# A change to a kernel

A Trainium2 kernel in Tile. Each change is traced through the code before it is run; then its result is given, and at the end why.

## The inputs

From the reference program:

~~~python
D_MODEL = 1024
BATCH = 1
SEQ = 512
DEPTH = 2
N_A = DEPTH // 2
N_B = DEPTH - N_A
PLE_DIM = 256
N_HEADS = 16
HEAD_DIM = 64
ROPE_DIM = 32
QK_DIM = HEAD_DIM + ROPE_DIM
Q_LORA = 384
KV_LORA = 256
MIX_WIDTH = N_HEADS * HEAD_DIM
MLA_IN = Q_LORA + KV_LORA + ROPE_DIM + MIX_WIDTH
SB_IN = 2 * MIX_WIDTH
ROPE_THETA = 10000.0
Q_BLOCK = 128
EPS = 1e-6
kernel_name = "yoco_mla_stickbreaking_hybrid"
_drawn_inputs = setup_inputs
def setup_inputs(seed: int = 0) -> dict:
    key = jax.random.key(seed)
    ks = jax.random.split(key, 24)
    def w(k, shape, fan_in):
        return jax.random.normal(k, shape, jnp.float32) * (fan_in ** -0.5)
    def gain(k, shape):
        return 1.0 + 0.02 * jax.random.normal(k, shape, jnp.float32)
    x = jax.random.normal(ks[0], (BATCH, SEQ, D_MODEL), jnp.float32)
    p = jax.random.normal(ks[1], (DEPTH, BATCH, SEQ, PLE_DIM), jnp.float32)
    offs = jax.random.randint(ks[2], (BATCH, 1), 0, 1024, dtype=jnp.int32)
    positions = offs + jnp.arange(SEQ, dtype=jnp.int32)[None, :]
    return {
        "x": x,
        "p": p,
        "positions": positions,
        "mla_ln_g": gain(ks[3], (N_A, D_MODEL)),
        "mla_w_in": w(ks[4], (N_A, D_MODEL, MLA_IN), D_MODEL),
        "mla_q_norm_g": gain(ks[5], (N_A, Q_LORA)),
        "mla_kv_norm_g": gain(ks[6], (N_A, KV_LORA)),
        "mla_w_q_up": w(ks[7], (N_A, Q_LORA, N_HEADS * QK_DIM), Q_LORA),
        "mla_w_kv_up": w(ks[8], (N_A, KV_LORA, N_HEADS * 2 * HEAD_DIM), KV_LORA),
        "mla_q_head_g": gain(ks[9], (N_A, QK_DIM)),
        "mla_k_head_g": gain(ks[10], (N_A, QK_DIM)),
        "mla_w_out": w(ks[11], (N_A, MIX_WIDTH, D_MODEL), MIX_WIDTH),
        "kv_ln_g": gain(ks[12], (D_MODEL,)),
        "w_kv_shared": w(ks[13], (D_MODEL, 2 * MIX_WIDTH), D_MODEL),
        "sb_ln_g": gain(ks[14], (N_B, D_MODEL)),
        "sb_w_in": w(ks[15], (N_B, D_MODEL, SB_IN), D_MODEL),
        "sb_w_out": w(ks[16], (N_B, MIX_WIDTH, D_MODEL), MIX_WIDTH),
        "ple_w_proj": w(ks[17], (DEPTH, PLE_DIM, D_MODEL), PLE_DIM),
        "ple_w_gate": w(ks[18], (DEPTH, D_MODEL, D_MODEL), D_MODEL),
    }
def setup_inputs(seed=0):
    import zlib
    import numpy as np
    out = dict(_drawn_inputs(seed))
    spreads = {}
    factors = {'mla_ln_g': 8.0,
     'mla_q_norm_g': 8.0,
     'mla_kv_norm_g': 8.0,
     'mla_q_head_g': 8.0,
     'mla_k_head_g': 8.0,
     'kv_ln_g': 8.0,
     'sb_ln_g': 8.0}
    for name, (base, spread) in spreads.items():
        noise = np.random.default_rng([zlib.crc32(name.encode()), seed]).standard_normal(out[name].shape)
        drawn = base * np.exp(spread * noise) if base else spread * noise
        out[name] = __import__('jax').numpy.asarray(drawn.astype(out[name].dtype))
    for name, factor in factors.items():
        out[name] = (out[name] * factor).astype(out[name].dtype)
    return out
~~~

## The kernel

This version passes the check below. Parts that the changes do not touch are left out, as marked.

~~~python
from contextlib import contextmanager
import concourse.bass as bass
from concourse import mybir
from concourse.masks import make_identity
F32 = mybir.dt.float32
F32R = mybir.dt.float32r
BF16 = mybir.dt.bfloat16
I32 = mybir.dt.int32
AF = mybir.ActivationFunctionType
ALU = mybir.AluOpType
AX = mybir.AxisListType
PSUM = bass.MemoryType.PSUM
DRAM = bass.MemoryType.DRAM
P = 128
S = 512
D = 1024
NK = D // P
NT = S // P
NH = 16
HD = 64
RD = 32
QK = HD + RD
QL = 384
KL = 256
GH = 4
NG = NH // GH
EPS = 1e-6
NEG = -1.0e30
NCOL = 29
C_LN, C_QN, C_KVN, C_KVLN, C_SBLN = 0, 8, 11, 13, 21
INV_FREQ = [1.0, 0.5623413324356079, 0.3162277638912201, 0.17782793939113617, 0.10000000149011612,
            0.05623412877321243, 0.03162277862429619, 0.017782794311642647, 0.009999999776482582,
            0.005623413249850273, 0.003162277862429619, 0.0017782794311642647, 0.0010000000474974513,
            0.000562341301701963, 0.0003162277862429619, 0.00017782794020604342]
PTC = 11 * P
WARM = 10
MLA_LEAD = (4, 4, 2)
SB_LEAD = 1
MLA_PRIO = (50, 50, 50, 50)
SB_PRIO = (0, 100, 0, 100)
MLA_FILL = (0, 100)
SB_FILL = (0, 300)
GATES = (4, 1, 1, 2, 0)
HALVES = (0, 0, 2, 6)
EMBEDS = (0, 8, 9)
SPREAD = "gst"
SPREAD_PLE = "gstt"
def _two_pi_parts():
    import math
    rest = 2.0 * math.pi
    parts = []
    for _ in range(2):
        e = math.floor(math.log2(abs(rest)))
        q = 2.0 ** (e - 11)
        c = round(rest / q) * q
        parts.append(c)
        rest -= c
    parts.append(rest)
    return parts
def f32(ap):
    return ap.bitcast(F32)
def trunk_kernel(tc, A):
    from contextlib import ExitStack
    with ExitStack() as ctx:
        Trunk(ctx, tc, A).run()
class Trunk:
    def __init__(self, ctx, tc, A):
        self.tc, self.nc, self.A = tc, tc.nc, A
        self.cp = ctx.enter_context(tc.tile_pool(name="cp", bufs=1))
        self.sp = ctx.enter_context(tc.tile_pool(name="sp", bufs=1))
        self.pp = ctx.enter_context(tc.tile_pool(name="pp", bufs=1, space=PSUM))
        self.dp = ctx.enter_context(tc.tile_pool(name="dp", bufs=1, space=DRAM))
        self.n = 0
    BUFS = {"A": 8, "B": 10, "qk": 8, "hat": 6, "gate": 8, "v": 2, "f": 6, "e": 12, "ws": 3, "wh": 2, "wl": 2, "R": 1,
            "sm": 16, "smg": 3, "g": 2, "s": 2, "t": 3, "o": 1}
    def t(self, shape, dt, tag):
        self.n += 1
        return self.sp.tile(shape, dt, tag=tag, name=f"{tag}{self.n}", bufs=self.BUFS[tag])
    def ps(self, shape, tag):
        self.n += 1
        return self.pp.tile(shape, F32, tag=tag, name=f"{tag}{self.n}", bufs=self.BUFS[tag])
    @contextmanager
    def pri(self, d):
        self.tc.cur_priority += d
        yield
        self.tc.cur_priority -= d
    def gps(self, shape):
        tag = self.cyc[0]
        self.cyc = self.cyc[1:] + tag
        return self.ps(shape, tag)
    def const(self, shape, dt, name):
        return self.cp.tile(shape, dt, tag=name, name=name)
    def mm3(self, ps, wh, wl, xh, xl, first, last):
        mm = self.nc.tensor.matmul
        mm(ps, lhsT=wh, rhs=xh, start=first, stop=False)
        mm(ps, lhsT=wh, rhs=xl, start=False, stop=False)
        mm(ps, lhsT=wl, rhs=xh, start=False, stop=last)
    def split_w(self, src, shape, lo_engine=None):
        nc = self.nc
        lo_engine = lo_engine or self.lo_engine
        wh = self.t(shape, F32R, "wh")
        wl = self.t(shape, F32R, "wl")
        nc.scalar.copy(out=wh, in_=src)
        lo_engine.tensor_tensor(out=wl, in0=src, in1=f32(wh), op=ALU.subtract)
        return wh, wl
    def load_w(self, src, shape):
        ws = self.t(shape, F32, "ws")
        self.nc.sync.dma_start(out=ws, in_=src)
        return ws
    def split_act(self, src, tag, scale=None, lo_engine=None):
        nc = self.nc
        if tag == "A":
            pair = self.t([P, 2, S], F32R, tag)
            hi, lo = pair[:, 0], pair[:, 1]
        else:
            hi, lo = [self.t([P, S], F32R, x) for x in ((tag, tag) if isinstance(tag, str) else tag)]
        if scale is None:
            nc.scalar.copy(out=hi, in_=src)
            (lo_engine or nc.vector).tensor_tensor(out=lo, in0=src, in1=f32(hi), op=ALU.subtract)
        else:
            nc.scalar.activation(hi, src, AF.Copy, scale=scale)
            nc.vector.scalar_tensor_tensor(out=lo, in0=src, scalar=scale, in1=f32(hi), op0=ALU.mult, op1=ALU.subtract)
        return hi, lo
    def gemm(self, w_dram, acts, evac, first=None):
        for m in range(w_dram.shape[0]):
            self.gemm_chunk(w_dram[m], m, acts, evac, k0=first(m) if first else 0)
    def gemm_chunk(self, *args, **kw):
        for _ in self.gemm_gen(*args, **kw):
            pass
    def gemm_gen(self, w_dram, m, acts, evac, gain=None, k0=0, k1=NK, parts=1):
        nc = self.nc
        nk = k1 - k0
        with self.pri(-self.wp):
            ws = self.load_w(w_dram[:, k0:k1], [P, nk, P])
            lo_engine = None
            if gain is not None:
                nc.gpsimd.tensor_tensor(out=ws, in0=ws, in1=gain.unsqueeze(2).to_broadcast((P, nk, P)), op=ALU.mult)
                lo_engine = self.sb_lo
            wh, wl = self.split_w(ws, [P, nk, P], lo_engine)
        w = S // parts
        for i in range(parts):
            cs = slice(i * w, (i + 1) * w)
            ps = self.gps([P, w])
            for k in range(nk):
                xh, xl = acts[k0 + k]
                with self.pri(self.mp):
                    self.mm3(ps, wh[:, k], wl[:, k], xh[:, cs], xl[:, cs], k == 0, k == nk - 1)
                if k == NK // 2 - 1 and k < nk - 1:
                    yield
            with self.pri(-self.wp):
                evac(m, ps, cs) if parts > 1 else evac(m, ps)
    def row_of(self, col):
        nc = self.nc
        ps = self.ps([P, S], "o")
        for t in range(NT):
            nc.tensor.transpose(ps[:, t * P:(t + 1) * P], col[:, t:t + 1].to_broadcast((P, P)), self.ident)
        r = self.t([P, S], F32, "R")
        nc.scalar.copy(out=r, in_=ps)
        return r
    def setup(self):
        nc, A = self.nc, self.A
        self.maskb = self.const([P, S], BF16, "maskb")
        nc.vector.memset(self.maskb, 0.0)
        idle = self.maskb[:, 0:S - P]
        wps = self.ps([P, S - P], "t")
        nc.scalar.activation(self.const([P, 1], F32, "tbl"), idle[:, 0:1], AF.Square)
        for _ in range(WARM):
            nc.tensor.matmul(wps, lhsT=idle[:, 0:P], rhs=idle, start=True, stop=True)
        self.ident = self.const([P, P], F32, "ident")
        make_identity(nc, self.ident)
        self.ones = self.const([P, P], F32, "ones")
        nc.vector.memset(self.ones, 1.0)
        self.mhalf = self.const([P, 1], F32, "mhalf")
        nc.vector.memset(self.mhalf, -0.5)
        self.mask = self.const([P, S], BF16, "mask")
        nc.gpsimd.memset(self.mask, 0.0)
        nc.gpsimd.affine_select(out=self.mask[:, S - P:S], in_=self.mask[:, S - P:S], pattern=[[-1, P]],
                                compare_op=ALU.is_ge, fill=NEG, base=0, channel_multiplier=1)
        nc.gpsimd.affine_select(out=self.maskb[:, S - P:S], in_=self.maskb[:, S - P:S], pattern=[[-1, P]],
                                compare_op=ALU.not_equal, fill=1.0, base=0, channel_multiplier=1)
        self.maskp = self.const([P, 3 * P], BF16, "maskp")
        nc.vector.memset(self.maskp, 0.0)
        for c in (1, 2):
            d = self.maskp[:, c * P:(c + 1) * P]
            nc.gpsimd.affine_select(out=d, in_=d, pattern=[[-1, P]], compare_op=ALU.not_equal, fill=1.0, base=0,
                                    channel_multiplier=1)
        self.pt = []
# ... lines 188 to 194 left out
    def load_small(self):
        nc, A = self.nc, self.A
        self.hg = self.const([QK, 2], F32, "hg")
        nc.sync.dma_start(out=self.hg, in_=A["head_cols"])
        self.grow = self.const([P, 2 * RD], F32, "grow")
        nc.sync.dma_start(out=self.grow, in_=A["rope_gains"].to_broadcast((P, 2 * RD)))
        self.pos = self.const([P, NT], I32, "pos")
        nc.sync.dma_start(out=self.pos, in_=A["positions"])
    def rope_tables(self):
        nc = self.nc
        v = nc.vector
        H = RD // 2
# ... lines 207 to 244 left out
    def rope(self, out, x, ct, st):
        nc = self.nc
        H = RD // 2
        t1 = self.t(list(x.shape), F32, "f")
        if len(x.shape) == 4:
            ct, st = [a.unsqueeze(2).to_broadcast(x.shape) for a in (ct, st)]
        lo, hi = [(slice(None),) * (len(x.shape) - 1) + (q,) for q in (slice(0, H), slice(H, RD))]
        nc.gpsimd.tensor_tensor(out=t1[lo], in0=x[hi], in1=st[lo], op=ALU.mult)
        nc.gpsimd.tensor_tensor(out=t1[hi], in0=x[lo], in1=st[hi], op=ALU.mult)
        nc.gpsimd.tensor_tensor(out=out, in0=x, in1=ct, op=ALU.mult)
        nc.gpsimd.tensor_tensor(out=out, in0=out, in1=t1, op=ALU.add)
    def mla_in(self):
        nc, A = self.nc, self.A
        gc = self.const([P, NCOL], F32, "gc")
        self.gc = gc
        MC = (QL + KL) // P
# ... lines 261 to 265 left out
        def square(k):
            if k == 0:
                nc.scalar.activation(sqx, xss[k], AF.Square)
            else:
                sq = self.t([P, S], F32, "f")
                nc.scalar.activation(sq, xss[k], AF.Square)
                nc.gpsimd.tensor_tensor(out=sqx, in0=sqx, in1=sq, op=ALU.add)
# ... lines 273 to 343 left out
    def k_rope(self):
        nc, v = self.nc, self.nc.vector
        t0, krc = self.krw
        ws = self.load_w(self.A["w_r"], [P, NK, RD])
# ... lines 348 to 371 left out
        self.rope(self.krot, kr, *self.tabs[1])
    def gate_raw(self, R, tag):
        def evac(m, ps):
            g = self.t([P, S], F32, tag)
            self.nc.vector.tensor_tensor(out=g, in0=ps, in1=R, op=ALU.mult)
            self.gates[m] = g
        return evac
    def silu(self, m):
        nc = self.nc
        sg = self.t([P, S], F32, "f")
        nc.scalar.activation(sg, self.gates[m], AF.Sigmoid)
        nc.gpsimd.tensor_tensor(out=self.gates[m], in0=self.gates[m], in1=sg, op=ALU.mult)
    def gated(self, m):
        o = self.outs[m]
        e = self.nc.gpsimd if m < NK - 1 else self.nc.vector
        e.tensor_tensor(out=o, in0=o, in1=self.gates[m], op=ALU.mult)
        self.og[m] = self.split_act(o, "A")
    def mla_group(self, g, res):
        nc, A, v = self.nc, self.A, self.nc.vector
# ... lines 391 to 422 left out
        V = self.t([P, NT, GH, 2 * HD], F32R, "v")
# ... lines 424 to 442 left out
        v.tensor_tensor(out=r4(fb), in0=r4(rk), in1=b4(self.sx), op=ALU.mult)
        eng = v if g < NG - 1 else nc.gpsimd
        for i, k in enumerate(kn):
            hs = slice(2 * i, 2 * i + 2)
            eng.tensor_tensor(out=k[:, :, :, 0:HD], in0=k[:, :, :, 0:HD],
                            in1=r4(fa)[:, :, hs].unsqueeze(3).to_broadcast((P, NT, 2, HD)), op=ALU.mult)
            eng.tensor_tensor(out=k[:, :, :, HD:QK], in0=self.krot.unsqueeze(2).to_broadcast((P, NT, 2, RD)),
                            in1=r4(fb)[:, :, hs].unsqueeze(3).to_broadcast((P, NT, 2, RD)), op=ALU.mult)
        res[:] = [qn, kn, sm, V]
    def v_evac(self, V, ps, scale):
        nc = self.nc
        hi, lo, src = V[:, :, 0:HD], V[:, :, HD:2 * HD], ps
        nc.scalar.activation(hi, src, AF.Copy, scale=scale)
        nc.vector.scalar_tensor_tensor(out=lo, in0=src, scalar=scale, in1=f32(hi), op0=ALU.mult, op1=ALU.subtract)
    def head_t(self, src, hh, scale):
        nc = self.nc
        ps = self.ps([QK, S], "t")
        for t in range(NT):
            nc.tensor.transpose(ps[:, t * P:(t + 1) * P], src[hh // 2][:, t, hh % 2], self.ident)
        hi = self.t([QK, S], F32R, "qk")
        lo = self.t([QK, S], F32R, "qk")
        if scale is None:
            nc.scalar.copy(out=hi, in_=ps)
            nc.vector.tensor_tensor(out=lo, in0=ps, in1=f32(hi), op=ALU.subtract)
        else:
            nc.scalar.activation(hi, ps, AF.Copy, scale=scale)
            nc.vector.scalar_tensor_tensor(out=lo, in0=ps, scalar=scale, in1=f32(hi), op0=ALU.mult, op1=ALU.subtract)
        return hi, lo
    def pt_evac(self, h, u, e, e0=None):
        nc = self.nc
        pt = self.pt[h % 2]
        if u == 0:
            blocks = [(e, c) for c in (2, 0, 1)] if e0 is None else [(e0, 0), (e, 0), (e, 1)]
        else:
            blocks = [(e, c) for c in (1, 0, 2, 3)[:u + 2]]
        ps = self.ps([P, len(blocks), P], "t")
        for i, (src, c) in enumerate(blocks):
            nc.tensor.transpose(ps[:, i], src[:, c * P:(c + 1) * P], self.ident)
        if u == 0:
            views = [x[:, 0:3 * P].rearrange("p (i q) -> p i q", q=P) for x in pt]
        else:
            views = [x[:, 3 * P:PTC].rearrange("p (i q) -> p i q", q=2 * P)[:, 0:u + 2, (u - 1) * P:u * P] for x in pt]
        nc.scalar.copy(out=views[0], in_=ps)
        nc.vector.tensor_tensor(out=views[1], in0=ps, in1=f32(views[0]), op=ALU.subtract)
    def av(self, h, V):
        nc = self.nc
        pt = self.pt[h % 2]
        hh = h % GH
        ps = self.ps([P, S], "o")
        for c in range(NT):
            q0 = (0, 1, 2, 2)[c] * P
            for i, x in enumerate(pt):
                if c == 0:
                    rhs = x[:, 0:10 * P].rearrange("p (i q) -> p i q", q=5 * P)[:, :, 0:2 * P]
                else:
                    rhs = x[:, (2, 7, 9)[c - 1] * P:(5, 9, 11)[c - 1] * P]
                nc.tensor.matmul(ps[:, q0:S], lhsT=V[:, c, hh], rhs=rhs,
                                 start=(c == 0 and i == 0), stop=(c == NT - 1 and i == 1))
        main, rest = (slice(0, HD), slice(HD, P)) if h % 2 == 0 else (slice(HD, P), slice(0, HD))
        if h % 2 == 0:
            self.outs[h // 2] = self.t([P, S], F32, self.out_tag)
        tmp = self.outs[h // 2]
        nc.scalar.copy(out=tmp[main], in_=ps[rest])
        nc.vector.tensor_tensor(out=tmp[main], in0=ps[main], in1=tmp[main], op=ALU.add)
    def mla_prep(self, h, qn, kn, sm, V):
        hh = h % GH
        return self.head_t(qn, hh, self.hs) + self.head_t(kn, hh, None) + (sm, V)
    def mla_front(self, h, j, qh, ql, kh, kl, sm, V):
        nc, v = self.nc, self.nc.vector
# ... lines 512 to 514 left out
        ps = self.ps([P, S], "s")
        self.mm3(ps[:, 0:nn], qh[:, js], ql[:, js], kh[:, 0:nn], kl[:, 0:nn], True, True)
        e = self.t([P, S], F32, "e")
        st = self.t([P, 4], F32, "sm")
        v.tensor_tensor_reduce(out=e[:, 0:n], in0=ps[:, 0:n], in1=self.mask[:, S - n:S], scale=1.0, scalar=-3.0e38,
                               op0=ALU.add, op1=ALU.max, accum_out=st[:, 0:1])
        i = j * GH + h % GH
        v.tensor_scalar(out=st[:, 1:2], in0=st[:, 0:1], scalar1=sm[:, 1, i:i + 1], scalar2=None, op0=ALU.mult)
        nc.scalar.activation(e[:, 0:n], e[:, 0:n], AF.Exp, bias=st[:, 1:2], scale=sm[:, 2, i:i + 1],
                             accum_out=st[:, 2:3])
        v.reciprocal(out=st[:, 3:4], in_=st[:, 2:3])
        if j >= (2 if h < NH // 2 else 0):
            nc.gpsimd.tensor_scalar(out=e[:, 0:n], in0=e[:, 0:n], scalar1=st[:, 3:4], scalar2=1.0,
                                    op0=ALU.mult, op1=ALU.mult)
        else:
            v.tensor_scalar(out=e[:, 0:n], in0=e[:, 0:n], scalar1=st[:, 3:4], scalar2=None, op0=ALU.mult)
        return e
    def sb_group(self, g, res):
        nc, A, v = self.nc, self.A, self.nc.vector
        ks, qs = {}, {}
        def evac(to, tag):
            def f(m, ps):
                r = self.t([P, S], F32, "f")
                v.tensor_tensor(out=r, in0=ps, in1=self.R2, op=ALU.mult)
                to[m] = self.split_act(r, tag)
            return f
        gkv = self.gc[:, C_KVLN:C_KVLN + NK]
        gsb = self.gc[:, C_SBLN:C_SBLN + NK]
        V = self.t([P, NT, GH, 2 * HD], F32R, "v")
        halves = []
        for i in range(2):
            src = self.load_w(A["w_v"][g, i], [P, NK // 2, GH * HD])
            gk = self.gc[:, C_KVLN + i * 4:C_KVLN + i * 4 + 4].unsqueeze(2).to_broadcast((P, 4, GH * HD))
            nc.gpsimd.tensor_tensor(out=src, in0=src, in1=gk, op=ALU.mult)
            halves.append(self.split_w(src, [P, 4, GH * HD], self.sb_lo))
        for t in range(NT):
            ts = slice(t * P, (t + 1) * P)
            ps = self.gps([P, GH, HD])
            for k in range(NK):
                xh, xl = self.x2[k]
                wh, wl = halves[k // 4]
                with self.pri(self.mp):
                    self.mm3(ps, xh[:, ts], xl[:, ts], wh[:, k % 4], wl[:, k % 4], k == 0, k == NK - 1)
            self.v_evac(V[:, t], ps, self.r2[:, t:t + 1])
            yield
        for m in (2 * g, 2 * g + 1):
            yield from self.gemm_gen(A["w_k"][m], m, self.x2, evac(ks, "B"), gkv)
            yield
        for m in (2 * g, 2 * g + 1):
            yield from self.gemm_gen(A["w_sq"][m], m, self.x2, evac(qs, "qk"), gsb)
            yield
        res[:] = [qs, ks, V]
    def sb_scores(self, u, qs, ks):
        nc = self.nc
        ps = [self.ps([P, S], "s") for _ in range(2)]
        parts = [(1, 0, 2), (0, 2, 2)] if u == 0 else [(u + 1, 0, u + 2)]
        terms = [(qs[0], ks[0]), (qs[0], ks[1]), (qs[1], ks[0])]
        for j, c0, nb in parts:
            for i, (q, k) in enumerate(terms):
                for hh in range(2):
                    rows = slice(hh * HD, (hh + 1) * HD)
                    nc.tensor.matmul(ps[hh][:, c0 * P:(c0 + nb) * P], lhsT=q[rows, j * P:(j + 1) * P],
                                     rhs=k[rows, 0:nb * P], start=i == 0, stop=i == 2, tile_position=(hh * HD, 0))
        return ps
    def sb_front(self, u, ps):
        nc, v = self.nc, self.nc.vector
        n = (3, 3, 4)[u] * P
        mask = self.maskp if u == 0 else self.maskb[:, S - n:S]
        oms, bs = [[self.t([P, S + 8], F32, "e") for _ in range(2)] for _ in range(2)]
        for om, p in zip(oms, ps):
            nc.scalar.activation(om[:, 0:n], p[:, 0:n], AF.Sigmoid, scale=-(HD ** -0.5))
            v.memset(om[:, n:n + 1], 0.0)
            if u == 0:
                v.memset(om[:, 2 * P - 1:2 * P], 0.0)
        for b, p in zip(bs, ps):
            nc.scalar.activation(b[:, 0:n], p[:, 0:n], AF.Sigmoid, scale=HD ** -0.5)
            if u == 0:
                v.memset(b[:, 2 * P - 1:2 * P], 0.0)
        for om, b in zip(oms, bs):
            x = om[:, 0:n][:, ::-1]
            v.tensor_tensor_scan(out=x, data0=x, data1=mask[:, ::-1], initial=0.0, op0=ALU.mult, op1=ALU.max)
            nc.gpsimd.tensor_tensor(out=b[:, 0:n], in0=b[:, 0:n], in1=om[:, 1:n + 1], op=ALU.mult)
        return bs
    def sb_layer(self, windows, pair, lead, off):
        hp = self.tc.high_priority
        NU = 3
        GS = NU * GH // 2
        bs = {}
        for i in range(NU * NH // 2 + lead):
            if i < NU * NH // 2:
                m, u = divmod(i, NU)
                g = i // GS
                qs, ks, V = self.groups[g]
                with hp(offset=off[1]):
                    bs[i] = self.sb_front(u, self.sb_scores(u, qs[m], ks[m]))
                n, gen = windows[g]
                for _ in range(n * (i % GS + 1) // GS - n * (i % GS) // GS):
                    next(gen, None)
                if i % GS == GS - 1:
                    for _ in gen:
                        pass
            b = i - lead
            if b >= 0:
                m, u = divmod(b, NU)
                e = bs.pop(b)
                with hp(offset=off[2]):
                    for hh in range(2):
                        self.pt_evac(2 * m + hh, u, e[hh])
                if u == NU - 1:
                    with hp(offset=off[3]):
                        for hh in range(2):
                            self.av(2 * m + hh, self.groups[m // 2][2])
                    pair(m)
    def pp_gemm(self, i):
        nc, A = self.nc, self.A
        pacts = []
        ps = self.load_w(A["pT"][i], [P, 2, S])
        for k in range(2):
            pacts.append(self.split_act(ps[:, k], "B"))
        self.ppt = [None] * NK
        for half in range(2):
            if half:
                big = self.t([P, NK // 2, S], F32, "v")
            wh, wl = self.split_w(self.load_w(A["w_pp"][i, half], [P, 4, 2, P]), [P, 4, 2, P])
            for mc in range(4):
                ps = self.gps([P, S])
                for k in range(2):
                    xh, xl = pacts[k]
                    self.mm3(ps, wh[:, mc, k], wl[:, mc, k], xh, xl, k == 0, k == 1)
                o = self.t([P, S], F32, "B") if half == 0 else big[:, mc]
                nc.scalar.copy(out=o, in_=ps)
                self.ppt[half * 4 + mc] = o
                if mc % 2:
                    yield
    def out_half(self, m, w_out, resid, tag):
        nc = self.nc
        def evac(m, ps):
            xs = self.t([P, S], F32, "f")
            nc.sync.dma_start(out=xs, in_=resid[m])
            self.part[m] = self.t([P, S], F32, tag)
            nc.vector.tensor_tensor(out=self.part[m], in0=ps, in1=xs, op=ALU.add)
        self.gemm_chunk(w_out[m], m, self.og, evac, k0=0, k1=NK // 2)
    def out_ple(self, i, w_out, resid, w_gate, finish, last_parts):
        nc, A, v = self.nc, self.A, self.nc.vector
        x1 = [None] * NK
        big = self.t([P, NK // 2, S], F32, "v")
        full = [big[:, m] if m < NK // 2 else self.t([P, S + 8], F32, "e")[:, 0:S] for m in range(NK)]
        def evac(m, ps):
            src = self.part.get(m)
            if src is None:
                src = self.t([P, S], F32, "f")
                nc.sync.dma_start(out=src, in_=resid[m])
            v.tensor_tensor(out=full[m], in0=ps, in1=src, op=ALU.add)
            x1[m] = self.split_act(full[m], ("qk", "gate"))
        self.lo_engine = v
        self.gemm(w_out, self.og, evac, lambda m: NK // 2 if m in self.part else 0)
        def evac2(m, ps, cs=slice(0, S)):
            g = self.t([P, S], F32, "f")[:, cs]
            nc.scalar.activation(g, ps, AF.Sigmoid)
            e = v if m == NK - 1 else nc.gpsimd
            e.tensor_tensor(out=g, in0=g, in1=self.ppt[m][:, cs], op=ALU.mult)
            v.tensor_tensor(out=g, in0=g, in1=full[m][:, cs], op=ALU.add)
            finish(m, g, cs)
        for m in range(NK):
            self.gemm_chunk(w_gate[m], m, x1, evac2, parts=last_parts if m == NK - 1 else 1)
    def layer(self, windows, prep, front, pair, prep_lead, lead, av_lag, off):
        hp = self.tc.high_priority
        heads, es = {}, {}
        NS = NH * NT
        GS = GH * NT
        done = [0] * NG
        for i in range(-prep_lead, NS + lead + av_lag):
# ... lines 687 to 709 left out
            if 0 <= c < NS and c % NT == NT - 1:
# ... lines 711 to 713 left out
                if h % 2:
                    pair(h // 2)
    def chain(self, *parts):
        for p in parts:
            if callable(p):
                p()
                yield
            else:
                yield from p
                yield
    def run(self):
        nc, A, v = self.nc, self.A, self.nc.vector
        self.lo_engine = nc.vector
        self.cyc = "g"
        self.wp, self.mp = 0, 0
# ... lines 729 to 733 left out
        self.groups = [[] for _ in range(NG)]
        self.out_tag = "f"
        self.part = {}
        def half(m):
            self.out_half(m, A["w_o"][0], self.xres, "gate" if m < NK // 2 else "hat")
        def gate1(m, act):
            yield from self.gemm_gen(A["w_g"][m], m, self.xacts, self.gate_raw(self.R1, "gate"))
            if act:
                self.silu(m)
        def silus():
            for m in range(GATES[0], NK):
                self.silu(m)
        grp = lambda g: self.mla_group(g, self.groups[g])
        self.k_rope()
        self.cyc = SPREAD
        for _ in grp(0):
# ... lines 750 to 753 left out
        windows = []
        self.ppg = self.pp_gemm(0)
        m0 = GATES[0]
        for w in range(NG):
# ... lines 758 to 761 left out
            for m in range(m0, m0 + GATES[w + 1]):
                parts.append(gate1(m, False))
                n += 2
            if m0 < NK and m0 + GATES[w + 1] == NK:
                parts.append(silus)
                n += 1
            m0 += GATES[w + 1]
            for m in range(sum(HALVES[:w]), sum(HALVES[:w + 1])):
                parts.append(lambda m=m: half(m))
                n += 1
            if w == NG - 1:
                pg = lambda: next(self.ppg, None)
                for x in EMBEDS:
                    parts.insert(x, pg)
                    n += 1
            windows.append((n, self.chain(*parts)))
        self.cyc = "g"
        self.wp, self.mp = MLA_FILL
        self.lo_engine = nc.gpsimd
        self.layer(windows, self.mla_prep, self.mla_front, self.gated, *MLA_LEAD, MLA_PRIO)
        self.cyc = SPREAD_PLE
        self.wp, self.mp = 0, 0
        for _ in self.ppg:
            pass
        x2d = self.dp.tile([NK, P, S], F32, tag="x2d", name="x2d")
        self.x2 = [None] * NK
        sqx = self.t([P, S], F32, "f")
        def fin0(m, x, cs):
            nc.sync.dma_start(out=x2d[m], in_=x)
            self.x2[m] = self.split_act(x, "A")
            if m == 0:
                nc.scalar.activation(sqx, x, AF.Square)
            else:
                sq = self.t([P, S], F32, "f")
                nc.scalar.activation(sq, x, AF.Square)
                nc.gpsimd.tensor_tensor(out=sqx, in0=sqx, in1=sq, op=ALU.add)
        self.out_ple(0, A["w_o"][0], self.xres, A["w_pg"][0], fin0, 1)
        sps = self.ps([P, NT], "o")
        for t in range(NT):
            nc.tensor.matmul(sps[:, t:t + 1], lhsT=sqx[:, t * P:(t + 1) * P], rhs=self.ones[:, 0:1],
                             start=True, stop=True)
        r2 = self.const([P, NT], F32, "r2")
        v.tensor_scalar(out=r2, in0=sps, scalar1=1.0 / D, scalar2=EPS, op0=ALU.mult, op1=ALU.add)
        nc.gpsimd.tensor_tensor(out=r2, in0=r2, in1=self.mhalf.to_broadcast((P, NT)), op=ALU.pow)
        self.r2 = r2
        self.R2 = self.row_of(r2)
        self.gates, self.outs, self.og = [[None] * NK for _ in range(3)]
        self.groups = [[] for _ in range(NG)]
        self.out_tag = "gate"
        gsb = self.gc[:, C_SBLN:C_SBLN + NK]
        def gate2(m):
            yield from self.gemm_gen(A["w_sg"][m], m, self.x2, self.gate_raw(self.R2, "f"), gsb)
            self.silu(m)
            if m in ready:
                self.gated(m)
        ready = set()
        def pair2(m):
            ready.add(m)
            if self.gates[m] is not None:
                self.gated(m)
        grp = lambda g: self.sb_group(g, self.groups[g])
        self.cyc = SPREAD
        for _ in grp(0):
            pass
        self.cyc = "g"
        windows = [(12, grp(1)),
                   (14, self.chain(grp(2), gate2(0))),
                   (16, self.chain(grp(3), gate2(1), gate2(2))),
                   (10, self.chain(*[gate2(m) for m in range(3, NK)]))]
        self.part = {}
        self.wp, self.mp = SB_FILL
        self.sb_layer(windows, pair2, SB_LEAD, SB_PRIO)
        self.cyc = SPREAD_PLE
        self.wp, self.mp = 0, 0
        for _ in self.pp_gemm(1):
            pass
        def fin1(m, x, cs):
            nc.sync.dma_start(out=A["out"][m][:, cs], in_=x)
        self.out_ple(1, A["w_o"][1], x2d, A["w_pg"][1], fin1, 2)
def pack(inp):
    import numpy as np
    f = {k: np.asarray(v) for k, v in inp.items()}
    c = np.ascontiguousarray
    def wst(w):
        k, m = w.shape
        return c(w.reshape(k // P, P, m // P, P).transpose(2, 1, 0, 3))
    def cols(g):
        return g.reshape(-1, P).T
    o = {}
    o["xT"] = c(np.concatenate([f["x"][0].T.reshape(NK, P, S), f["mla_ln_g"][0].reshape(NK, P, 1)], axis=2))
# ... lines 852 to 855 left out
    o["head_cols"] = c(np.stack([f["mla_q_head_g"][0], f["mla_k_head_g"][0]], axis=1))
    o["rope_gains"] = c(np.concatenate([f["mla_q_head_g"][0][HD:], f["mla_k_head_g"][0][HD:]])[None])
    w = f["mla_w_in"][0]
    o["w_c"] = c(w[:, :QL + KL]).reshape(NK, P, QL + KL)
    o["w_r"] = c(w[:, QL + KL:QL + KL + RD].reshape(NK, P, RD).transpose(1, 0, 2))
    o["w_g"] = wst(w[:, QL + KL + RD:])
    o["w_q"] = c(f["mla_w_q_up"][0].reshape(3, P, NG, GH * QK).transpose(2, 1, 0, 3))
    kv = f["mla_w_kv_up"][0].reshape(2, P, NG, GH, 2, HD).transpose(2, 1, 0, 4, 3, 5)
    o["w_kv"] = c(kv).reshape(NG, P, 2, 2 * GH * HD)
    o["w_o"] = np.stack([wst(f["mla_w_out"][0]), wst(f["sb_w_out"][0])])
    o["w_pg"] = np.stack([wst(f["ple_w_gate"][i]) for i in range(2)])
    o["w_pp"] = np.stack([c(f["ple_w_proj"][i].reshape(2, P, 2, 4, P).transpose(2, 1, 3, 0, 4)) for i in range(2)])
    o["w_k"] = wst(f["w_kv_shared"][:, :D])
    o["w_v"] = c(f["w_kv_shared"][:, D:].reshape(2, 4, P, NG, GH * HD).transpose(3, 0, 2, 1, 4))
    o["w_sq"] = wst(f["sb_w_in"][0][:, :D])
    o["w_sg"] = wst(f["sb_w_in"][0][:, D:])
    return o
def kernel(**inputs):
    import numpy as np
# ... lines 875 to 879 left out
    A = {}
    for n, a in arrays.items():
        A[n] = nc.dram_tensor(f"in_{n}", a.shape, mybir.dt.from_np(a.dtype), kind="ExternalInput").ap()
    A["out"] = nc.dram_tensor("out", [NK, P, S], F32, kind="ExternalOutput").ap()
# ... lines 884 to 889 left out
~~~

## The check

Each version is built for the chip and then run in the instruction-level simulator with its race detector on. The run must end, and the outputs must be finite and agree with the reference within bounds. A version can fail by a data race, a semaphore race, a deadlock, NaN or inf, wrong values, a read of memory that it has not written, or a refusal by the build. The simulator fills memory that was never written with NaN and refuses most reads of bytes that still belong to an earlier tile. Tile gives a tile its slot at its first write; tiles of one tag take their slots in the order in which the code first writes them, while other ready work may be reordered; a deadlock over slots is found when the kernel is built. The race detector takes semaphore waits and drains, with what follows from them, as order. Queue order serves between TensorE's matmuls and transposes, except in the row-tile case below; on another engine it does not order a compute instruction's write after an earlier compute instruction's read, whatever the distance. It also counts as data races, when nothing orders them, two engines on one PSUM bank and 32-partition quadrant, reads included; two matmuls from different row tiles of one tiling mode into one bank and quadrant; and two Pool instructions in which different Q7 cores both read or both write the same 16 partitions, the cores being counted from each operand's start partition. A wait on an engine's compute instruction covers its earlier compute instructions. Most reads of SBUF or PSUM bytes last written under another tensor's name are refused, padding included.

## Change 1, to the kernel above

~~~diff
--- before.py
+++ after.py
@@ -35,11 +35,8 @@
 PTC = 11 * P
 WARM = 10
 MLA_LEAD = (4, 4, 2)
-SB_LEAD = 1
 MLA_PRIO = (50, 50, 50, 50)
-SB_PRIO = (0, 100, 0, 100)
 MLA_FILL = (0, 100)
-SB_FILL = (0, 300)
 GATES = (4, 1, 1, 2, 0)
 HALVES = (0, 0, 2, 6)
 EMBEDS = (0, 8, 9)
@@ -71,6 +68,8 @@
         self.pp = ctx.enter_context(tc.tile_pool(name="pp", bufs=1, space=PSUM))
         self.dp = ctx.enter_context(tc.tile_pool(name="dp", bufs=1, space=DRAM))
         self.n = 0
+        self.lin = False
+        self.last_pe = None
     BUFS = {"A": 8, "B": 10, "qk": 8, "hat": 6, "gate": 8, "v": 2, "f": 6, "e": 12, "ws": 3, "wh": 2, "wl": 2, "R": 1,
             "sm": 16, "smg": 3, "g": 2, "s": 2, "t": 3, "o": 1}
     def t(self, shape, dt, tag):
@@ -90,8 +89,20 @@
         return self.ps(shape, tag)
     def const(self, shape, dt, name):
         return self.cp.tile(shape, dt, tag=name, name=name)
+    def pe(self, ins):
+        if self.lin:
+            if self.last_pe is not None:
+                self.tc.add_manual_dep(ins.ins, self.last_pe.name,
+                                       mybir.DependencyInfo(mybir.DependencyClass.NoSync, mybir.DependencyReason.DATA),
+                                       reason="order")
+            self.last_pe = ins.ins
+        return ins
+    def mm(self, *a, **kw):
+        return self.pe(self.nc.tensor.matmul(*a, **kw))
+    def tr(self, *a):
+        return self.pe(self.nc.tensor.transpose(*a))
     def mm3(self, ps, wh, wl, xh, xl, first, last):
-        mm = self.nc.tensor.matmul
+        mm = self.mm
         mm(ps, lhsT=wh, rhs=xh, start=first, stop=False)
         mm(ps, lhsT=wh, rhs=xl, start=False, stop=False)
         mm(ps, lhsT=wl, rhs=xh, start=False, stop=last)
@@ -127,7 +138,7 @@
     def gemm_chunk(self, *args, **kw):
         for _ in self.gemm_gen(*args, **kw):
             pass
-    def gemm_gen(self, w_dram, m, acts, evac, gain=None, k0=0, k1=NK, parts=1):
+    def gemm_gen(self, w_dram, m, acts, evac, gain=None, k0=0, k1=NK, parts=1, fine=False):
         nc = self.nc
         nk = k1 - k0
         with self.pri(-self.wp):
@@ -145,7 +156,7 @@
                 xh, xl = acts[k0 + k]
                 with self.pri(self.mp):
                     self.mm3(ps, wh[:, k], wl[:, k], xh[:, cs], xl[:, cs], k == 0, k == nk - 1)
-                if k == NK // 2 - 1 and k < nk - 1:
+                if (fine or k == NK // 2 - 1) and k < nk - 1:
                     yield
             with self.pri(-self.wp):
                 evac(m, ps, cs) if parts > 1 else evac(m, ps)
@@ -477,7 +488,7 @@
             blocks = [(e, c) for c in (1, 0, 2, 3)[:u + 2]]
         ps = self.ps([P, len(blocks), P], "t")
         for i, (src, c) in enumerate(blocks):
-            nc.tensor.transpose(ps[:, i], src[:, c * P:(c + 1) * P], self.ident)
+            self.tr(ps[:, i], src[:, c * P:(c + 1) * P], self.ident)
         if u == 0:
             views = [x[:, 0:3 * P].rearrange("p (i q) -> p i q", q=P) for x in pt]
         else:
@@ -496,7 +507,7 @@
                     rhs = x[:, 0:10 * P].rearrange("p (i q) -> p i q", q=5 * P)[:, :, 0:2 * P]
                 else:
                     rhs = x[:, (2, 7, 9)[c - 1] * P:(5, 9, 11)[c - 1] * P]
-                nc.tensor.matmul(ps[:, q0:S], lhsT=V[:, c, hh], rhs=rhs,
+                self.mm(ps[:, q0:S], lhsT=V[:, c, hh], rhs=rhs,
                                  start=(c == 0 and i == 0), stop=(c == NT - 1 and i == 1))
         main, rest = (slice(0, HD), slice(HD, P)) if h % 2 == 0 else (slice(HD, P), slice(0, HD))
         if h % 2 == 0:
@@ -532,15 +543,22 @@
     def sb_group(self, g, res):
         nc, A, v = self.nc, self.A, self.nc.vector
         ks, qs = {}, {}
-        def evac(to, tag):
-            def f(m, ps):
-                r = self.t([P, S], F32, "f")
-                v.tensor_tensor(out=r, in0=ps, in1=self.R2, op=ALU.mult)
-                to[m] = self.split_act(r, tag)
-            return f
+        def k_evac(m, ps):
+            r = self.t([P, S], F32, "f")
+            v.tensor_tensor(out=r, in0=ps, in1=self.R2, op=ALU.mult)
+            ks[m] = self.split_act(r, "B")
+        def q_evac(m, ps):
+            qs[m] = self.split_act(ps, "qk")
         gkv = self.gc[:, C_KVLN:C_KVLN + NK]
         gsb = self.gc[:, C_SBLN:C_SBLN + NK]
+        for m in (2 * g, 2 * g + 1):
+            yield from self.gemm_gen(A["w_k"][m], m, self.x2, k_evac, gkv, fine=True)
+            yield
+        for m in (2 * g, 2 * g + 1):
+            yield from self.gemm_gen(A["w_sq"][m], m, self.x2, q_evac, gsb, fine=True)
+            yield
         V = self.t([P, NT, GH, 2 * HD], F32R, "v")
+        res[:] = [qs, ks, V]
         halves = []
         for i in range(2):
             src = self.load_w(A["w_v"][g, i], [P, NK // 2, GH * HD])
@@ -553,19 +571,12 @@
             for k in range(NK):
                 xh, xl = self.x2[k]
                 wh, wl = halves[k // 4]
-                with self.pri(self.mp):
-                    self.mm3(ps, xh[:, ts], xl[:, ts], wh[:, k % 4], wl[:, k % 4], k == 0, k == NK - 1)
+                self.mm3(ps, xh[:, ts], xl[:, ts], wh[:, k % 4], wl[:, k % 4], k == 0, k == NK - 1)
+                if k % 2 and k < NK - 1:
+                    yield
             self.v_evac(V[:, t], ps, self.r2[:, t:t + 1])
             yield
-        for m in (2 * g, 2 * g + 1):
-            yield from self.gemm_gen(A["w_k"][m], m, self.x2, evac(ks, "B"), gkv)
-            yield
-        for m in (2 * g, 2 * g + 1):
-            yield from self.gemm_gen(A["w_sq"][m], m, self.x2, evac(qs, "qk"), gsb)
-            yield
-        res[:] = [qs, ks, V]
     def sb_scores(self, u, qs, ks):
-        nc = self.nc
         ps = [self.ps([P, S], "s") for _ in range(2)]
         parts = [(1, 0, 2), (0, 2, 2)] if u == 0 else [(u + 1, 0, u + 2)]
         terms = [(qs[0], ks[0]), (qs[0], ks[1]), (qs[1], ks[0])]
@@ -573,21 +584,24 @@
             for i, (q, k) in enumerate(terms):
                 for hh in range(2):
                     rows = slice(hh * HD, (hh + 1) * HD)
-                    nc.tensor.matmul(ps[hh][:, c0 * P:(c0 + nb) * P], lhsT=q[rows, j * P:(j + 1) * P],
-                                     rhs=k[rows, 0:nb * P], start=i == 0, stop=i == 2, tile_position=(hh * HD, 0))
+                    self.mm(ps[hh][:, c0 * P:(c0 + nb) * P], lhsT=q[rows, j * P:(j + 1) * P],
+                            rhs=k[rows, 0:nb * P], start=i == 0, stop=i == 2, tile_position=(hh * HD, 0))
         return ps
     def sb_front(self, u, ps):
         nc, v = self.nc, self.nc.vector
         n = (3, 3, 4)[u] * P
         mask = self.maskp if u == 0 else self.maskb[:, S - n:S]
+        spans = [(1, 0, 2 * P), (0, 2 * P, n)] if u == 0 else [(u + 1, 0, n)]
         oms, bs = [[self.t([P, S + 8], F32, "e") for _ in range(2)] for _ in range(2)]
         for om, p in zip(oms, ps):
-            nc.scalar.activation(om[:, 0:n], p[:, 0:n], AF.Sigmoid, scale=-(HD ** -0.5))
+            for j, a, z in spans:
+                nc.scalar.activation(om[:, a:z], p[:, a:z], AF.Sigmoid, scale=self.qsc[:, 0, j:j + 1])
             v.memset(om[:, n:n + 1], 0.0)
             if u == 0:
                 v.memset(om[:, 2 * P - 1:2 * P], 0.0)
         for b, p in zip(bs, ps):
-            nc.scalar.activation(b[:, 0:n], p[:, 0:n], AF.Sigmoid, scale=HD ** -0.5)
+            for j, a, z in spans:
+                nc.scalar.activation(b[:, a:z], p[:, a:z], AF.Sigmoid, scale=self.qsc[:, 1, j:j + 1])
             if u == 0:
                 v.memset(b[:, 2 * P - 1:2 * P], 0.0)
         for om, b in zip(oms, bs):
@@ -595,44 +609,55 @@
             v.tensor_tensor_scan(out=x, data0=x, data1=mask[:, ::-1], initial=0.0, op0=ALU.mult, op1=ALU.max)
             nc.gpsimd.tensor_tensor(out=b[:, 0:n], in0=b[:, 0:n], in1=om[:, 1:n + 1], op=ALU.mult)
         return bs
-    def sb_layer(self, windows, pair, lead, off):
-        hp = self.tc.high_priority
+    def sb_layer(self, windows, pair):
         NU = 3
         GS = NU * GH // 2
-        bs = {}
-        for i in range(NU * NH // 2 + lead):
-            if i < NU * NH // 2:
+        N = NU * NH // 2
+        bs, ready = {}, None
+        for i in range(N + 2):
+            n, gen = windows[min(i // GS, len(windows) - 1)]
+            turns = GS if i < N else 2
+            step = i % GS if i < N else i - N
+            quota = n * (step + 1) // turns - n * step // turns
+            marks = [quota * x // 6 for x in range(7)]
+            def fill(a, z):
+                for _ in range(marks[z] - marks[a]):
+                    next(gen, None)
+            if i < N:
                 m, u = divmod(i, NU)
-                g = i // GS
-                qs, ks, V = self.groups[g]
-                with hp(offset=off[1]):
-                    bs[i] = self.sb_front(u, self.sb_scores(u, qs[m], ks[m]))
-                n, gen = windows[g]
-                for _ in range(n * (i % GS + 1) // GS - n * (i % GS) // GS):
-                    next(gen, None)
-                if i % GS == GS - 1:
-                    for _ in gen:
-                        pass
-            b = i - lead
-            if b >= 0:
-                m, u = divmod(b, NU)
+                qs, ks, V = self.groups[i // GS]
+                bs[i] = self.sb_front(u, self.sb_scores(u, qs[m], ks[m]))
+            fill(0, 1)
+            if ready is not None:
+                self.av(2 * ready, self.groups[ready // 2][2])
+            fill(1, 3)
+            b = i - 1
+            if 0 <= b < N:
                 e = bs.pop(b)
-                with hp(offset=off[2]):
-                    for hh in range(2):
-                        self.pt_evac(2 * m + hh, u, e[hh])
-                if u == NU - 1:
-                    with hp(offset=off[3]):
-                        for hh in range(2):
-                            self.av(2 * m + hh, self.groups[m // 2][2])
-                    pair(m)
-    def pp_gemm(self, i):
+                self.pt_evac(2 * (b // NU), b % NU, e[0])
+            fill(3, 4)
+            if ready is not None:
+                self.av(2 * ready + 1, self.groups[ready // 2][2])
+                pair(ready)
+                ready = None
+            fill(4, 5)
+            if 0 <= b < N:
+                self.pt_evac(2 * (b // NU) + 1, b % NU, e[1])
+                if b % NU == NU - 1:
+                    ready = b // NU
+            fill(5, 6)
+            if i < N and i % GS == GS - 1 or i == N + 1:
+                for _ in gen:
+                    pass
+    def pp_gemm(self, i, halves=(0, 1), early="B", fine=False):
         nc, A = self.nc, self.A
         pacts = []
         ps = self.load_w(A["pT"][i], [P, 2, S])
         for k in range(2):
             pacts.append(self.split_act(ps[:, k], "B"))
-        self.ppt = [None] * NK
-        for half in range(2):
+        if halves[0] == 0:
+            self.ppt = [None] * NK
+        for half in halves:
             if half:
                 big = self.t([P, NK // 2, S], F32, "v")
             wh, wl = self.split_w(self.load_w(A["w_pp"][i, half], [P, 4, 2, P]), [P, 4, 2, P])
@@ -641,10 +666,12 @@
                 for k in range(2):
                     xh, xl = pacts[k]
                     self.mm3(ps, wh[:, mc, k], wl[:, mc, k], xh, xl, k == 0, k == 1)
-                o = self.t([P, S], F32, "B") if half == 0 else big[:, mc]
+                    if fine and k == 0:
+                        yield
+                o = self.t([P, S], F32, early) if half == 0 else big[:, mc]
                 nc.scalar.copy(out=o, in_=ps)
                 self.ppt[half * 4 + mc] = o
-                if mc % 2:
+                if fine or mc % 2:
                     yield
     def out_half(self, m, w_out, resid, tag):
         nc = self.nc
@@ -796,6 +823,8 @@
                 nc.scalar.activation(sq, x, AF.Square)
                 nc.gpsimd.tensor_tensor(out=sqx, in0=sqx, in1=sq, op=ALU.add)
         self.out_ple(0, A["w_o"][0], self.xres, A["w_pg"][0], fin0, 1)
+        for _ in self.pp_gemm(1, (0,), "hat"):
+            pass
         sps = self.ps([P, NT], "o")
         for t in range(NT):
             nc.tensor.matmul(sps[:, t:t + 1], lhsT=sqx[:, t * P:(t + 1) * P], rhs=self.ones[:, 0:1],
@@ -805,12 +834,15 @@
         nc.gpsimd.tensor_tensor(out=r2, in0=r2, in1=self.mhalf.to_broadcast((P, NT)), op=ALU.pow)
         self.r2 = r2
         self.R2 = self.row_of(r2)
+        self.qsc = self.const([P, 2, NT], F32, "qsc")
+        for i, x in enumerate((-(HD ** -0.5), HD ** -0.5)):
+            v.tensor_scalar(out=self.qsc[:, i], in0=r2, scalar1=x, scalar2=None, op0=ALU.mult)
         self.gates, self.outs, self.og = [[None] * NK for _ in range(3)]
         self.groups = [[] for _ in range(NG)]
         self.out_tag = "gate"
         gsb = self.gc[:, C_SBLN:C_SBLN + NK]
         def gate2(m):
-            yield from self.gemm_gen(A["w_sg"][m], m, self.x2, self.gate_raw(self.R2, "f"), gsb)
+            yield from self.gemm_gen(A["w_sg"][m], m, self.x2, self.gate_raw(self.R2, "f"), gsb, fine=True)
             self.silu(m)
             if m in ready:
                 self.gated(m)
@@ -824,17 +856,16 @@
         for _ in grp(0):
             pass
         self.cyc = "g"
-        windows = [(12, grp(1)),
-                   (14, self.chain(grp(2), gate2(0))),
-                   (16, self.chain(grp(3), gate2(1), gate2(2))),
-                   (10, self.chain(*[gate2(m) for m in range(3, NK)]))]
         self.part = {}
-        self.wp, self.mp = SB_FILL
-        self.sb_layer(windows, pair2, SB_LEAD, SB_PRIO)
+        windows = [(48, grp(1)),
+                   (57, self.chain(gate2(0), grp(2))),
+                   (57, self.chain(gate2(1), grp(3))),
+                   (48, self.chain(*[gate2(m) for m in range(2, NK)])),
+                   (8, self.pp_gemm(1, (1,), fine=True))]
+        self.lin = True
+        self.sb_layer(windows, pair2)
+        self.lin = False
         self.cyc = SPREAD_PLE
-        self.wp, self.mp = 0, 0
-        for _ in self.pp_gemm(1):
-            pass
         def fin1(m, x, cs):
             nc.sync.dma_start(out=A["out"][m][:, cs], in_=x)
         self.out_ple(1, A["w_o"][1], x2d, A["w_pg"][1], fin1, 2)
~~~

### Trace

1. Hunks in order.
 - Constants: `SB_LEAD`, `SB_PRIO`, `SB_FILL` go.
 - `__init__`: `lin`, `last_pe`. New `pe`, `mm`, `tr` add a NoSync edge per TensorE instruction while `lin` is set; `mm3`, `pt_evac`, `av`, `sb_scores` use them.
 - `gemm_gen`: `fine` yields after each k.
 - `sb_group`: K and Q GEMMs come before V; Q is no longer multiplied by `R2`; `res` is set before V is filled.
 - `sb_front`: per-span `scale=self.qsc[...]`.
 - `sb_layer`: new interleave; `av` is delayed by one trip.
 - `pp_gemm`: `halves`, `early`, `fine`.
 - `run`: `pp_gemm(1, (0,), "hat")` before `sps`, new const `qsc` (32 bytes a partition), five windows, `lin` on around `sb_layer`.

2. Names. The only printed uses of the removed constants were in the old `sb_layer` call and its `SB_FILL` line, both replaced. `sb_scores` drops `nc` and no longer uses it. `self.tr(ps[:, i], src..., self.ident)` passes three positionals to `transpose`, as the old call did. The edge is `add_manual_dep(ins.ins, self.last_pe.name, DependencyInfo(NoSync, DATA), reason=...)`, the documented argument form. Which end waits is not printed here; if the new instruction follows the previous one, the chain is plain code order on TensorE.

3. Does forced code order on TensorE create a cycle with slots? That needs a TensorE instruction waiting for a release that a later TensorE instruction gives. Each tag follows. First the trip counts: `NU=3`, `GS=6`, `N=24`, so i runs 0..25, with `windows[4]` at i=24, 25.

4. Generator counts. A fine GEMM yields 7 times. `sb_group` has 4×(7+1)=32, then V 4×(3+1)=16, total 48. `gate2` plus chain yield is 8; `grp` in a chain is 49; 57 in all. Six gates give 48. `pp_gemm` with one half and `fine` gives 4×2=8. All agree with the windows, and `for _ in gen` at i=5, 11, 17, 23, 25 finishes any rest. So `self.groups[i // GS]` is filled before i=6, 12, 18; group 0 is drained before the layer.

5. Attention buffers `pt`. For b=2 (m=0, u=2) trip i=3 ends with `ready = 0`. Trip i=4 calls `av(0)` before `pt_evac(2, 0, e[0])`, both on `pt[0]`; then `av(1)` before `pt_evac(3, ...)` on `pt[1]`. Could the next write land before `av` is issued? No: it is later in code, so it is tracked as a WAR. The last: b=23 at i=24 sets `ready=7`; i=25 does `av(14)`, `av(15)`, `pair(7)`. With i=25, b=24 is outside `0 <= b < N`, so nothing is popped. Every pair is served once.

6. Tag "v", 2 slots. V0 and V1 replace the two `big` tiles of layer 0, whose last readers (`evac2`) come earlier in code. V2's first `v_evac` comes after 8+32+3 ticks of window 1, about i=10; V0's last reader `av(3)` is at i=7. V3 stands likewise: V1's last read is at i=13, V3 starts about i=16. `pp_gemm`'s `big` at i=24 needs V2, last read at i=19. `out_ple(1)`'s `big` needs V3, last read at i=25, earlier in code. No cycle.

7. Tag "B", 10 slots. `pp_gemm(1,(0,))` uses 4 for `pacts`, dead before group 0. ks0 and ks1 take 8. ks2 starts in window 1, when ks0's last scores (i=5) are issued. At i=24 the second `pacts` needs 4 while ks3, last read by the scores of i=23, holds at most 4 and ks2 is dead. Tag "qk": qs0 and qs1 fill 8; qs2 comes after i=5. Both close.

8. Tag "hat", 6 slots. The four embed tiles now live through `out_ple(1)`. The layer-0 `part` tiles under "hat" end in `evac` of `out_ple(0)`, and layer 1 runs with `self.part = {}` and no `out_half`. `self.ppt = [None] * NK` is reset only for `halves[0] == 0`, after `out_ple(0)` has read its own list; the second call fills 4..7 and leaves 0..3. All eight have writers before `evac2`.

9. Tag "A", 8 slots, is the sharpest: `x2` fills all eight until gate 7's matmuls (i=23), while `gated(0)` is called at i=6 and its `split_act(o, "A")` has to wait. Does anything TensorE needs before i=23 wait behind it? The copy holds `o`, tag "gate", which has eight slots for eight `outs`. The gate tile in "f" is freed by the Pool multiply, which needs no "A" slot. No TensorE instruction before `out_ple(1)` reads `og`. Other ready ScalarE work may pass the unslotted copy. It closes.

10. Tag "f", 6 slots. gate2(m) runs at i=6, 12, then m=2..7 at i=18..23; pairs arrive at i=3m+4. Gates 0..6 are consumed by `if m in ready` or soon after; gate 7 waits for `pair(7)` at i=25. So about one gate, `sg` and an `r` live together. `sqx` ends at `sps`, and `pp_gemm` between them takes no "f". Could `pair2` see a raw gate before `silu`? No yield lies between `evac` and `self.silu(m)`.

11. Tags "ws", "wh", "wl". V's `halves` hold both `wh` slots; the windows run one generator at a time, so the next `split_w` is later in code. "e": four tiles a trip plus two of the previous, under 12. PSUM "s": two per trip, freed by ScalarE reads of the previous trip; "o": one, freed by `av`'s evacuation.

12. Mathematics. Scores row p of block j is query j·128+p, and `r2[:, j]` holds that token's factor, as `v_evac(V[:, t], ps, self.r2[:, t:t+1])` uses it. Spans: u=0 gives j=1 on 0..255 and j=0 on 256..383, matching `parts`; u=1 gives j=2 on 384 columns; u=2 gives j=3 on 512. Raw q times scaled k times r2·0.125 equals the old product. Both signs are written to `qsc` by VectorE before any read. A `[P,1]` scale operand is legal: the Trainium skill's ScalarE page lists per-partition pointer operands for scale.

13. PSUM races. `q_evac` has ScalarE and VectorE both read `ps`, and the skill's PSUM page says even reads by two engines collide. VectorE also reads `hi`, written by the ScalarE copy, so it waits. In `sb_front` only ScalarE reads the bank. Row tiles keep separate banks `ps[0]`, `ps[1]`; reuse of a slot passes through ScalarE reads. Unfinished "g" groups across yields share no bank with the interleaved work.

14. Weighing. No fault follows. The riskiest access is the delayed `av` against the next `pt_evac` on the same `pt`, closed by `self.av(2 * ready, ...)` standing before `self.pt_evac(2 * (b // NU), ...)`; the residual risk is a slot cycle or an edge sense under forced TensorE order. The forecast is that the version should pass.

Verdict before the run: it passes the check (chance of passing: 85 in 100).

### Result

The version passed the check.

## Why change 1 passed

A near version deadlocked:

~~~text
DeadlockException: Deadlock detected!
Tile wh977_4887 (needed by I-4889, InstTensorCopy from kernel.py::114) is waiting for a slot of tag 'wh' of pool 'sp' (bufs=2); all of that tag's slots are held by wh954_4694, wh957_4701.
Tile ws1020_5114 (needed by I-5115, InstDMACopy from kernel.py::119) is waiting for a slot of tag 'ws' of pool 'sp' (bufs=3); all of that tag's slots are held by ws1005_5037, ws976_4884, ws990_4950.
Tile v952_4690 (needed by I-4730, InstActivation from kernel.py::466) is waiting for a slot of tag 'v' of pool 'sp' (bufs=2); all of that tag's slots are held by v816_3826, v859_4133.
[cut]
~~~

From that version to this one:

~~~diff
--- before.py
+++ after.py
@@ -552,5 +552,12 @@
         gkv = self.gc[:, C_KVLN:C_KVLN + NK]
         gsb = self.gc[:, C_SBLN:C_SBLN + NK]
+        for m in (2 * g, 2 * g + 1):
+            yield from self.gemm_gen(A["w_k"][m], m, self.x2, k_evac, gkv, fine=True)
+            yield
+        for m in (2 * g, 2 * g + 1):
+            yield from self.gemm_gen(A["w_sq"][m], m, self.x2, q_evac, gsb, fine=True)
+            yield
         V = self.t([P, NT, GH, 2 * HD], F32R, "v")
+        res[:] = [qs, ks, V]
         halves = []
         for i in range(2):
@@ -570,11 +577,4 @@
             self.v_evac(V[:, t], ps, self.r2[:, t:t + 1])
             yield
-        for m in (2 * g, 2 * g + 1):
-            yield from self.gemm_gen(A["w_k"][m], m, self.x2, k_evac, gkv, fine=True)
-            yield
-        for m in (2 * g, 2 * g + 1):
-            yield from self.gemm_gen(A["w_sq"][m], m, self.x2, q_evac, gsb, fine=True)
-            yield
-        res[:] = [qs, ks, V]
     def sb_scores(self, u, qs, ks):
         ps = [self.ps([P, S], "s") for _ in range(2)]
@@ -858,8 +858,8 @@
         self.cyc = "g"
         self.part = {}
-        windows = [(56, self.chain(grp(1), gate2(0))),
-                   (56, self.chain(grp(2), gate2(1))),
-                   (64, self.chain(grp(3), gate2(2), gate2(3))),
-                   (32, self.chain(*[gate2(m) for m in range(4, NK)])),
+        windows = [(48, grp(1)),
+                   (57, self.chain(gate2(0), grp(2))),
+                   (57, self.chain(gate2(1), grp(3))),
+                   (48, self.chain(*[gate2(m) for m in range(2, NK)])),
                    (8, self.pp_gemm(1, (1,), fine=True))]
         self.lin = True
~~~

The easiest break is tag "v" (`bufs` 2) under the forced TensorE order from `pe`. V2 needs V0's slot, and V0's last reader is `av(3)` in trip i=7.

In the passing version the lines `for m in (2 * g, 2 * g + 1)` for K and Q stand before V, and `self.chain(gate2(0), grp(2))` puts a gate first. V2's first `v_evac` therefore falls in call 8+32+4=44 of window 1. The cumulative quotas are 9, 19, 28, 38, 47, 57, so that is trip i=10, after i=7.

The near version had V first and `self.chain(grp(2), gate2(1))`. With 9 calls in i=6, V2's first `v_evac` is call 4, the second is call 8, and call 9 starts a third "g" tile. "g" has two slots, so that matmul needs the first `v_evac`. That needs V0's slot, which needs `av(2)` and `av(3)`, chained behind the matmul.

The message fits: v952_4690, needed by an InstActivation, waits while v816_3826 and v859_4133 (likely V0 and V1) hold the tag. wh954_4694 and wh957_4701 are likely V2's `halves`. The rule comes from the code's chain and slot counts; the message, cut as printed, shows the slot waits but not the TensorE chain that closes the cycle.

On a chip. No chip run of this version is shown, and a pass in the simulator leaves that open.

The trace in hindsight. The forecast was right. Step 6 decided it: "V2's first `v_evac` comes after 8+32+3 ticks of window 1, about i=10", against `av(3)` at i=7. Recounted, 43 calls precede it and the 44th falls in i=10. V3 at i=16 against i=13, and `big` at i=24 against i=19, also hold. Step 4's 48, 57, 48 and 8 are right.

The run settles step 2's open edge direction and step 14's slot cycle as far as the build and this simulator go. Step 11 does not treat tag "t". No step's verdict rested on left-out lines.

To carry over. When a change forces TensorE into code order and interleaves a generator, count in which trip each tile's first write falls, and check that the last TensorE reader of the slot it takes over comes before any matmul that must wait on that write.
